# A change to a kernel

A Trainium2 kernel in Tile. Each change is traced through the code before it is run; then its result is given, and at the end why.

## The inputs

From the reference program:

~~~python
D_MODEL = 2048
BATCH = 1
SEQ = 256
DEPTH = 1
MIX_WIDTH = D_MODEL
DIFF_WIDTH = MIX_WIDTH // 2
MLA_WIDTH = MIX_WIDTH - DIFF_WIDTH
DIFF_HEAD_DIM = 64
DIFF_V_DIM = 2 * DIFF_HEAD_DIM
DIFF_HEADS = DIFF_WIDTH // DIFF_V_DIM
DIFF_ROT_DIM = DIFF_HEAD_DIM // 4
ROPE_THETA = 500000.0
LAMBDA_INIT_STD = 0.1
MLA_V_DIM = 128
MLA_HEADS = MLA_WIDTH // MLA_V_DIM
MLA_NOPE_DIM = 128
MLA_ROPE_DIM = 64
MLA_ROPE_THETA = 10000.0
Q_LORA_RANK = D_MODEL // 4
KV_LORA_RANK = D_MODEL // 8
D_FF = 4 * D_MODEL
Q_BLOCK = 128
NORM_EPS = 1e-6
N_MOD = 6
DIFF_Q_COLS = DIFF_HEADS * 2 * DIFF_HEAD_DIM
DIFF_K_COLS = DIFF_HEADS * 2 * DIFF_HEAD_DIM
DIFF_V_COLS = DIFF_HEADS * DIFF_V_DIM
IN_COLS = DIFF_Q_COLS + DIFF_K_COLS + DIFF_V_COLS + Q_LORA_RANK + KV_LORA_RANK + MLA_ROPE_DIM
kernel_name = "hybrid_diffattn_mla_sqrelu_adaln_encoder"
~~~

The reference program's inputs, by name, type and shape:

~~~text
x: float32 [1, 256, 2048]
c: float32 [1, 2048]
positions: int32 [1, 256]
w_ada: float32 [1, 2048, 12288]
b_ada: float32 [1, 12288]
g_norm_mix: float32 [1, 2048]
w_in: float32 [1, 2048, 3904]
lambda_q1: float32 [1, 64]
lambda_k1: float32 [1, 64]
lambda_q2: float32 [1, 64]
lambda_k2: float32 [1, 64]
g_diff_sub: float32 [1, 128]
g_q_a: float32 [1, 512]
w_q_b: float32 [1, 512, 1536]
g_kv_a: float32 [1, 256]
w_kv_b: float32 [1, 256, 2048]
w_out: float32 [1, 2048, 2048]
g_norm_ffn: float32 [1, 2048]
w_ff1: float32 [1, 2048, 8192]
w_ff2: float32 [1, 8192, 2048]
g_final: float32 [2048]
~~~

## The kernel

This version passes the check below. Parts that the changes do not touch are left out, as marked.

~~~python
from contextlib import ExitStack
import numpy as np
import concourse.bass as bass
import concourse.tile as tile
from concourse import mybir
from concourse.bass_isa import ReduceOp
from concourse.masks import make_identity
from concourse._compat import with_exitstack
F32 = mybir.dt.float32
F32R = mybir.dt.float32r
I32 = mybir.dt.int32
AF = mybir.ActivationFunctionType
ALU = mybir.AluOpType
AX = mybir.AxisListType
P = 128
D = 2048
S = 256
T = S // P
KT = D // P
H = 8
DH = 64
DV = 128
ROT = 16
RH = ROT // 2
QL = 512
KVL = 256
NOPE = 128
ROPE = 64
DFF = 8192
QK_COLS = 2 * H * DV
V_COLS = H * DV
LAT = QL + KVL + ROPE
IN_COLS = QK_COLS + V_COLS + LAT
EPS = 1e-6
LAMBDA_INIT = 0.8 - 0.6 * float(np.exp(-0.3 * 0))
GROUPS = ((0, 2), (2, 4), (6, 4), (10, 6))
ADA_AHEAD = 1.3
RAW_BUFS = 5
W_BUFS = 4
TWO_PI = 2.0 * np.pi
INV_2PI = float(np.float32(1.0 / TWO_PI))
RND = 12582912.0
PI_LO = float(np.nextafter(np.float32(np.pi), np.float32(0)))
HALF_PI_HI = float(np.float32(np.pi / 2))
HALF_PI_LO = float(np.float32(np.pi / 2 - HALF_PI_HI))
def _pieces():
    out, rest = [], TWO_PI
    for _ in range(3):
        m, e = np.frexp(rest)
        piece = float(np.ldexp(np.floor(m * 256.0) / 256.0, e))
        out.append(piece)
        rest -= piece
    out.append(float(np.float32(rest)))
    return out
PIECES = _pieces()
@with_exitstack
def encoder_layer(ctx: ExitStack, tc: tile.TileContext, x, c, positions, w_ada, b_ada, g_norm_mix, w_in,
# ... lines 58 to 60 left out
    v, s, g, pe, sy = nc.vector, nc.scalar, nc.gpsimd, nc.tensor, nc.sync
    def kview(w):
        return w.rearrange("(kt p) n -> p kt n", p=P)
    w_ada_v, w_in_v, w_q_v, w_kv_v = kview(w_ada), kview(w_in), kview(w_q_b), kview(w_kv_b)
    w_out_v, w_ff1_v, w_ff2_v = kview(w_out), kview(w_ff1), kview(w_ff2)
    const = ctx.enter_context(tc.tile_pool(name="const", bufs=1))
    wp = ctx.enter_context(tc.tile_pool(name="wp", bufs=1))
    act = ctx.enter_context(tc.tile_pool(name="act", bufs=1))
    small = ctx.enter_context(tc.tile_pool(name="small", bufs=4))
    ps_stack = ctx.enter_context(ExitStack())
    psum = ps_stack.enter_context(tc.tile_pool(name="psum", bufs=4, space=bass.MemoryType.PSUM))
    cur = {"psum": psum, "mm": 4, "at": 4}
    def bank(name, tag="at"):
        return cur["psum"].tile([P, 512], F32, tag=tag, name=name, bufs=cur[tag])
    def raw_tile(shape, name):
        return wp.tile(shape, F32, tag="raw", name=name, bufs=RAW_BUFS)
    def split(shape, src, name):
        hi = wp.tile(shape, F32R, tag="hi", name=name + "_hi", bufs=W_BUFS)
        lo = wp.tile(shape, F32R, tag="lo", name=name + "_lo", bufs=W_BUFS)
        s.copy(hi, src)
        v.tensor_tensor(lo, src, hi.bitcast(F32), ALU.subtract)
        return hi, lo
    def rstd_of(ss, n, name, eps=EPS):
        w = ss.shape[-1]
        ms = small.tile([P, w], F32, tag=f"ms{w}", name=name + "_ms")
        v.tensor_scalar(ms, ss, 1.0 / n, eps, op0=ALU.mult, op1=ALU.add)
        r = small.tile([P, w], F32, tag=f"rs{w}", name=name + "_rs")
        g.tensor_tensor(r, ms, mhalf[:, 0:w], ALU.pow)
        return r
    def run(*streams):
        todo = [[0.0, i, w, it] for i, (w, it) in enumerate(streams)]
        while todo:
            todo.sort(key=lambda e: (e[0], e[1]))
            e = todo[0]
            try:
                e[0] += next(e[3]) / e[2]
            except StopIteration:
                todo.pop(0)
    def chain(*its):
        for it in its:
            yield from it
    ident = const.tile([P, P], F32, name="ident")
    make_identity(nc, ident)
    ones = const.tile([P, P], F32, name="ones")
    g.memset(ones, 1.0)
    mhalf = const.tile([P, 16], F32, name="mhalf")
    g.memset(mhalf, -0.5)
    def load_x(name):
        tiles = [act.tile([P, D], F32, tag=f"x{t}", name=f"{name}{t}") for t in range(T)]
        for t in range(T):
            sy.dma_start(tiles[t], x[t * P:(t + 1) * P, :])
        return tiles
    cols = const.tile([P, P], F32, name="cols")
    cs = const.tile([P, KT], F32, name="cs")
    bs1 = const.tile([P, KT], F32, name="bs1")
    gsub = const.tile([P, 1], F32, name="gsub")
    nlam = const.tile([P, 1], F32, name="nlam")
    NA = S + T * RH
    trig = const.tile([P, 2, NA], F32, name="trig")
    cosT, sinT = trig[:, 0, 0:S], trig[:, 1, 0:S]
    mf = const.tile([P, 2, KT], F32, name="mf")
    col = {}
    def ccol(nm, i=0, n=1):
        return cols[:, col[nm] + i:col[nm] + i + n]
    mix_stack = ctx.enter_context(ExitStack())
    proj_pool = mix_stack.enter_context(tc.tile_pool(name="proj", bufs=1))
    qk = [proj_pool.tile([P, QK_COLS], F32, tag=f"qk{t}", name=f"qk{t}") for t in range(T)]
    dv = [proj_pool.tile([P, V_COLS], F32, tag=f"dv{t}", name=f"dv{t}") for t in range(T)]
    lat = [proj_pool.tile([P, LAT], F32, tag=f"lat{t}", name=f"lat{t}") for t in range(T)]
    p1_stack = ctx.enter_context(ExitStack())
    p1 = p1_stack.enter_context(tc.tile_pool(name="p1", bufs=1))
    xt = load_x("x_in")
    stage = p1.tile([P, P], F32, name="stage")
    rows = 0
    for nm, src, n in (("c", c, 16), ("b_shift", b_ada[0:D], 16), ("b_scale", b_ada[D:2 * D], 16),
                       ("g_mix", g_norm_mix, 16), ("g_ffn", g_norm_ffn, 16),
                       ("g_q", g_q_a, 4), ("g_kv", g_kv_a, 2), ("g_sub", g_diff_sub, 1)):
        s.dma_start(stage[rows:rows + n, :], src.rearrange("(r p) -> r p", p=P))
        col[nm] = rows
        rows += n
    pst = bank("pst")
    pe.transpose(pst[:, 0:rows], stage[0:rows, :], ident[0:rows, 0:rows])
    v.tensor_copy(cols[:, 0:rows], pst[:, 0:rows])
    cexp = small.tile([P, KT], F32, tag="cexp", name="cexp", bufs=1)
    v.tensor_scalar(cexp, ccol("c", 0, 16), -1.0, 80.0, op0=ALU.mult, op1=ALU.min)
    s.activation(cexp, cexp, AF.Exp)
    v.tensor_scalar(cexp, cexp, 1.0, None, op0=ALU.add)
    v.reciprocal(cexp, cexp)
    v.tensor_tensor(cs, cexp, ccol("c", 0, 16), ALU.mult)
    cpad = p1.tile([P, KT, 32], F32, name="cpad")
    g.memset(cpad, 0.0)
    v.tensor_copy(cpad[:, :, 0], cs)
    v.tensor_scalar(bs1, ccol("b_scale", 0, 16), 1.0, None, op0=ALU.add)
    v.tensor_scalar(gsub, ccol("g_sub"), 1.0 - LAMBDA_INIT, None, op0=ALU.mult)
    def rotary_and_lambda():
        with tc.tile_pool(name="ang", bufs=1) as ap:
            cst = ap.tile([P, 16], F32, name="cst")
            s.dma_start(cst, consts)
            posi = ap.tile([P, S + T], I32, name="posi")
            s.dma_start(posi[:, 0:S], positions.partition_broadcast(P))
            s.dma_start(posi[:, S:S + T], positions.rearrange("(t p) -> p t", p=P))
            lamv = ap.tile([P, 4, DH], F32, name="lamv")
            for i, src in enumerate((lq1, lk1, lq2, lk2)):
                s.dma_start(lamv[:, i, :], src.partition_broadcast(P))
            lprod = ap.tile([P, 2, DH], F32, name="lprod")
            v.tensor_tensor(lprod[:, 0, :], lamv[:, 0, :], lamv[:, 1, :], ALU.mult)
            v.tensor_tensor(lprod[:, 1, :], lamv[:, 2, :], lamv[:, 3, :], ALU.mult)
            lsum = ap.tile([P, 2], F32, name="lsum")
            v.tensor_reduce(lsum, lprod, AX.X, ALU.add)
            s.activation(lsum, lsum, AF.Exp)
            v.tensor_tensor(nlam, lsum[:, 0:1], lsum[:, 1:2], ALU.subtract)
            v.tensor_scalar(nlam, nlam, LAMBDA_INIT, -1.0, op0=ALU.add, op1=ALU.mult)
            posf = ap.tile([P, S + T], F32, name="posf")
            v.tensor_copy(posf, posi)
            ang = ap.tile([P, NA], F32, name="ang")
# ... lines 176 to 179 left out
            kk = ap.tile([P, NA], F32, name="kk")
# ... lines 181 to 190 left out
            v.tensor_scalar(trig[:, 1, 0:S], trig[:, 1, 0:S], cst[:, 1:2], None, op0=ALU.mult)
    def block(w_view, k0, nk, c0, w, lhs_hi, lhs_lo, name, evac, lk0=None):
        lk0 = k0 if lk0 is None else lk0
        nh = [(0, w // 2), (w // 2, w - w // 2)]
        ps = None
        for k in range(0, nk, 2):
            raw = raw_tile([P, 2, w], f"{name}_r{k}")
            sy.dma_start(raw, w_view[:, k0 + k:k0 + k + 2, c0:c0 + w])
            wt = [split([P, w], raw[:, i, :], f"{name}_w{k + i}") for i in range(2)]
            if ps is None:
                ps = [[bank(f"{name}_p{t}{j}", "mm") for j in range(2)] for t in range(T)]
            first, last = k == 0, k + 2 >= nk
            order = [(t, i) for t in range(T) for i in range(2)] if last else \
                [(t, i) for i in range(2) for t in range(T)]
            for t, i in order:
                hi, lo = wt[i]
                sl = slice(t * P, (t + 1) * P)
                for li, (lhs, rhs) in enumerate(((lhs_hi, hi), (lhs_hi, lo), (lhs_lo, hi))):
                    for j, (n0, nw) in enumerate(nh):
                        pe.matmul(ps[t][j][:, 0:nw], lhsT=lhs[(lk0 + k + i) // 8][:, (lk0 + k + i) % 8, sl], rhs=rhs[:, n0:n0 + nw],
                                  start=(first and i == 0 and li == 0), stop=(last and i == 1 and li == 2))
            if last:
                for t in range(T):
                    for j, (n0, nw) in enumerate(nh):
                        evac(t, j, n0, nw, ps[t][j][:, 0:nw])
            yield 5.2 * w / 1024
    def ada_cols(which, k0, nk, name, hold):
        w = nk * P
        pg = bank(name + "_pg", "at")
# ... lines 220 to 229 left out
        ev = small.tile([P, 512], F32, tag="tmp", name=name + "_ev", bufs=2)
        s.copy(ev[:, 0:w], pg[:, 0:w])
        hold.append(ev)
    def ada_group(gi):
        k0, nk = GROUPS[gi]
        while nk > 0:
            n = min(nk, 4)
            yield from ada_part(k0, n)
            k0, nk = k0 + n, nk - n
    def ada_part(k0, nk):
        hold = []
# ... lines 241 to 248 left out
        md = small.tile([P, 16], F32, tag="md", name=f"md{gi}", bufs=2)
# ... lines 250 to 252 left out
        for i in range(nk):
            xk = xnT[(k0 + i) // 8][:, (k0 + i) % 8, :]
            v.tensor_scalar(xk, xk, md[:, i:i + 1], md[:, nk + i:nk + i + 1],
                            op0=ALU.mult, op1=ALU.add)
        for i in range(0, nk, 2):
            hf, k = divmod(k0 + i, 8)
            sl = slice(k, k + 2)
            s.copy(hT_hi[hf][:, sl, :], xnT[hf][:, sl, :])
            v.tensor_tensor(hT_lo[hf][:, sl, :], xnT[hf][:, sl, :], hT_hi[hf][:, sl, :].bitcast(F32), ALU.subtract)
    def ada_acc(which, half, name, done):
        acc = act.tile([P, 1024], F32, tag="adah", name=f"{name}{half}", bufs=1)
        c0 = which * D + half * 1024
        g.memset(acc, 0.0)
        sy.dma_start(acc[0:1, :], b_ada[c0:c0 + 1024].unsqueeze(0))
        for k in range(0, KT, 2):
            raw = raw_tile([P, 2, 1024], f"{name}{half}_r{k}")
            sy.dma_start(raw, w_ada_v[:, k:k + 2, c0:c0 + 1024])
            for i in range(2):
                v.scalar_tensor_tensor(acc, raw[:, i, :], cs[:, k + i:k + i + 1], acc, op0=ALU.mult, op1=ALU.add)
            yield 1.0
        done(acc, half)
    def ada_gate(which, gate, name):
        def done(acc, half):
            for j in range(2):
                g.partition_all_reduce(gate[:, half * 1024 + j * 512:half * 1024 + (j + 1) * 512],
                                       acc[:, j * 512:(j + 1) * 512], P, ReduceOp.add)
        for half in range(2):
            yield from ada_acc(which, half, name, done)
    def ada_ffn(which, row, name):
        def done(acc, half):
            pcf = bank(f"{name}{half}_pc")
            for k in range(8):
                pe.matmul(pcf[:, k:k + 1], lhsT=acc[:, k * P:(k + 1) * P], rhs=ones[:, 0:1], start=True, stop=True)
            dst = mf[:, row, half * 8:half * 8 + 8]
            if row == 0:
                v.tensor_scalar(dst, pcf[:, 0:8], 1.0, None, op0=ALU.add)
                v.tensor_tensor(dst, dst, ccol("g_ffn", half * 8, 8), ALU.mult)
            else:
                v.tensor_copy(dst, pcf[:, 0:8])
        for half in range(2):
            yield from ada_acc(which, half, name, done)
    def pair(name, halves, dt=F32R):
        return [[act.tile([P, 8, S], dt, tag=f"h{hf}{part}", name=f"{name}{hf}{part}") for hf in halves]
                for part in range(2)]
    hT_hi, hT_lo = pair("hT", (0, 1))
    xnT = [act.tile([P, 8, S], F32, tag=f"n{hf}", name=f"xnT{hf}") for hf in range(2)]
    for t in range(T):
        ss = small.tile([P, 1], F32, tag="ss", name=f"ss{t}")
        s.activation(qk[t], xt[t], AF.Square, accum_out=ss)
        r = rstd_of(ss, D, f"mix{t}")
        v.tensor_scalar(qk[t], xt[t], r, None, op0=ALU.mult)
    for kp in range(0, KT, 2):
# ... lines 305 to 308 left out
        v.tensor_copy(xnT[kp // 8][:, kp % 8:kp % 8 + 2, :], pt.rearrange("p (k q) -> p k q", k=2))
    def in_block(gi, part):
        k0, nk = GROUPS[gi]
        c0, w, dst, d0 = ((QK_COLS + V_COLS, LAT, lat, 0), (2048, 1024, dv, 0), (0, 1024, qk, 0),
                          (1024, 1024, qk, 1024))[part]
        def evac(t, j, n0, nw, ps):
            dd = dst[t][:, d0 + n0:d0 + n0 + nw]
            if gi == 0:
                s.copy(dd, ps)
            else:
                v.tensor_tensor(dd, ps, dd, ALU.add)
        return block(w_in_v, k0, nk, c0, w, hT_hi, hT_lo, f"in{gi}_{c0}", evac)
    NG = len(GROUPS)
    run((1.0, ada_group(0)))
    rotary_and_lambda()
    for gi in range(NG - 1):
        k0, nk = GROUPS[gi]
        na = 2 * GROUPS[gi + 1][1]
        run((10.3 * nk, chain(*[in_block(gi, p_) for p_ in range(4)])), (na * ADA_AHEAD, ada_group(gi + 1)))
    p1_stack.close()
    at_stack = mix_stack
    at = at_stack.enter_context(tc.tile_pool(name="at", bufs=1))
    nq = QL // P
    nkv = KVL // P
    cq_hi, cq_lo = (act.tile([P, nq + nkv, S], F32R, tag=f"n{i}", name=f"cq{i}") for i in range(2))
    mla_f = act.tile([P, D], F32, tag="x0", name="mla_f")
    mla_r = act.tile([P, D], F32R, tag="x1", name="mla_r")
    kn = mla_f[:, 0:1024].rearrange("p (h q) -> p h q", h=4)
    vm = mla_f[:, 1024:2048].rearrange("p (t h e) -> p t h e", t=T, h=4)
    rw = mla_r.rearrange("p (x y k a b c) -> p x y k a b c", x=2, y=2, k=nq, a=2, b=2)
    krz = at.tile([P, 2, S], F32, name="krz")
    def rope_T(pt, name):
        t1 = small.tile([P, S], F32, tag="r1", name=name + "_r1", bufs=2)
        t2 = small.tile([P, S], F32, tag="r2", name=name + "_r2", bufs=2)
        v.tensor_tensor(t1, pt[:, 0:S], cosT, ALU.mult)
        v.tensor_tensor(t2, pt[:, S:2 * S], sinT, ALU.mult)
        return t1, t2
    def latent_prep():
        g.memset(krz, 0.0)
        kpd = []
        for t in range(T):
            for nm, o, n in (("q", 0, QL), ("kv", QL, KVL)):
                junk = small.tile([P, QL], F32, tag="tmp", name=f"junk{nm}{t}", bufs=2)
                ss = small.tile([P, 1], F32, tag="ss", name=f"ss{nm}{t}")
                s.activation(junk[:, 0:n], lat[t][:, o:o + n], AF.Square, accum_out=ss)
                r = rstd_of(ss, n, f"l{nm}{t}")
                v.tensor_scalar(lat[t][:, o:o + n], lat[t][:, o:o + n], r, None, op0=ALU.mult)
            kp_ = lat[t][:, QL + KVL:LAT]
            kd = at.tile([P, 4, DH], F32, tag="qr", name=f"kpd{t}", bufs=3)
            g.tensor_copy(kd[:, 0:2, :], kp_.unsqueeze(1).broadcast_to((P, 2, DH)))
            g.tensor_copy(kd[:, 2:4, 0:32], kp_[:, 32:64].unsqueeze(1).broadcast_to((P, 2, 32)))
            g.tensor_copy(kd[:, 2:4, 32:64], kp_[:, 0:32].unsqueeze(1).broadcast_to((P, 2, 32)))
            kpd.append(kd)
        for kp in range(0, nq + nkv, 2):
            pt = bank(f"lT{kp}")
            for i in range(2):
                for t in range(T):
                    pe.transpose(pt[:, i * S + t * P:i * S + (t + 1) * P], lat[t][:, (kp + i) * P:(kp + i + 1) * P],
                                 ident)
            for i in range(2):
                k = kp + i
                gc = ccol("g_q", k) if k < nq else ccol("g_kv", k - nq)
                s.activation(cq_hi[:, k, :], pt[:, i * S:(i + 1) * S], AF.Copy, scale=gc)
                v.scalar_tensor_tensor(cq_lo[:, k, :], pt[:, i * S:(i + 1) * S], gc, cq_hi[:, k, :].bitcast(F32),
                                       op0=ALU.mult, op1=ALU.subtract)
            yield 0.5
        pt = bank("krT")
        for o in range(2):
            for t in range(T):
                pe.transpose(pt[:, o * S + t * P:o * S + (t + 1) * P],
                             kpd[t][:, 2 * o:2 * o + 2, :].rearrange("p a b -> p (a b)"), ident)
        t1, t2 = rope_T(pt, "kr")
        v.tensor_tensor(krz[0:64, 0, :], t1[0:64, :], t2[0:64, :], ALU.add)
        v.tensor_tensor(krz[64:128, 1, :], t1[64:128, :], t2[64:128, :], ALU.add)
        yield 0.5
    def three(ps, pairs):
        m = len(pairs) * 3
        i = 0
        for (ah, al), (bh, bl) in pairs:
            for a_, b_ in ((ah, bh), (ah, bl), (al, bh)):
                pe.matmul(ps, lhsT=a_, rhs=b_, start=(i == 0), stop=(i == m - 1))
                i += 1
    def latent_kv(cg):
        raw = raw_tile([P, nkv, 1024], f"kv_r{cg}")
        sy.dma_start(raw, w_kv_v[:, :, cg * 1024:(cg + 1) * 1024])
        kvs = [split([P, 4, 256], raw[:, i, :].rearrange("p (h e) -> p h e", h=4), f"kv{cg}_{i}")
               for i in range(nkv)]
        for pr in range(2):
            pk = bank(f"pk{cg}{pr}")
            for i in range(2):
                hh = 2 * pr + i
                three(pk[:, i * S:(i + 1) * S],
                      [((kvs[k][0][:, hh, 0:P], kvs[k][1][:, hh, 0:P]), (cq_hi[:, nq + k, :], cq_lo[:, nq + k, :]))
                       for k in range(nkv)])
            s.copy(kn[:, 2 * pr:2 * pr + 2, :], pk.rearrange("p (h q) -> p h q", h=2))
            yield 1.3
        for t in range(T):
            pv = bank(f"pv{cg}{t}")
            tl = slice(t * P, (t + 1) * P)
            three(pv, [((cq_hi[:, nq + k, tl], cq_lo[:, nq + k, tl]),
                        (kvs[k][0][:, :, P:2 * P], kvs[k][1][:, :, P:2 * P])) for k in range(nkv)])
            s.copy(vm[:, t, :, :], pv.rearrange("p (h e) -> p h e", h=4))
            yield 1.3
    def latent_q(hp, hold):
        raw = raw_tile([P, nq, 384], f"q_r{hp}")
        sy.dma_start(raw, w_q_v[:, :, hp * 384:(hp + 1) * 384])
        qs = [split([P, 2, 2, 192], raw[:, 2 * i:2 * i + 2, :].rearrange("p k (h e) -> p k h e", h=2),
                    f"q{hp}_{i}") for i in range(2)]
        for part in range(2):
            for i in range(2):
                src = qs[i][part].bitcast(F32)
                for k in range(2):
                    s.copy(rw[:, part, 0, 2 * i + k].rearrange("p a b c -> p a (b c)"), src[:, k, :, NOPE:192])
                    for hf in range(2):
                        s.copy(rw[:, part, 1, 2 * i + k, :, 1 - hf, :],
                               src[:, k, :, NOPE + 32 * hf:NOPE + 32 * hf + 32])
        qn = at.tile([P, 2, S], F32, tag="qn", name=f"qn{hp}", bufs=2)
        pq = bank(f"pq{hp}")
        for i in range(2):
            three(pq[:, i * S:(i + 1) * S],
                  [((qs[k // 2][0][:, k % 2, i, 0:P], qs[k // 2][1][:, k % 2, i, 0:P]), (cq_hi[:, k, :], cq_lo[:, k, :]))
                   for k in range(nq)])
            yield 1.3
        s.copy(qn, pq.rearrange("p (h q) -> p h q", h=2))
        pr_ = bank(f"pr{hp}")
        for o in range(2):
            three(pr_[:, o * S:(o + 1) * S],
                  [((rw[:, 0, o, k].rearrange("p a b c -> p (a b c)"), rw[:, 1, o, k].rearrange("p a b c -> p (a b c)")),
                    (cq_hi[:, k, :], cq_lo[:, k, :])) for k in range(nq)])
            yield 1.3
        qr = at.tile([P, S], F32, tag="qr", name=f"qr{hp}", bufs=3)
        t1, t2 = rope_T(pr_, f"qr{hp}")
        v.tensor_tensor(qr, t1, t2, ALU.add)
        hold.append((qn, qr))
    def softmax_rows(sc, scale, p, sums, name):
        nm = small.tile([P, 2], F32, tag="nm", name=name + "_nm")
        v.tensor_reduce(nm, sc, AX.X, ALU.max, negate=True)
        v.tensor_scalar(nm, nm, scale, None, op0=ALU.mult)
        for i in range(2):
            s.activation(p[:, i, :], sc[:, i, :], AF.Exp, bias=nm[:, i:i + 1], scale=scale,
                         accum_out=sums[:, i:i + 1])
        v.reciprocal(sums, sums)
    def latent_head(h, qn, qr):
        i, hh = h % 2, h % 4
        sc = bank(f"ms{h}")
        for t in range(T):
            pe.matmul(sc[:, t * S:(t + 1) * S], lhsT=qn[:, i, t * P:(t + 1) * P], rhs=kn[:, hh, :],
                      start=True, stop=False)
            pe.matmul(sc[:, t * S:(t + 1) * S], lhsT=qr[:, t * P:(t + 1) * P], rhs=krz[:, i, :],
                      start=False, stop=True)
        yield 1.8
        p = p_buf()
        sums = small.tile([P, 2], F32, tag="sums", name=f"msum{h}")
        softmax_rows(sc.rearrange("p (t k) -> p t k", t=2), float((NOPE + ROPE) ** -0.5), p, sums, f"m{h}")
        for t in range(T):
            v.tensor_scalar(p[:, t, :], p[:, t, :], sums[:, t:t + 1], None, op0=ALU.mult)
        tp = bank(f"mtp{h}")
        for kt in range(T):
            for t in range(T):
                pe.transpose(tp[:, kt * S + t * P:kt * S + (t + 1) * P], p[:, t, kt * P:(kt + 1) * P], ident)
        pT = pT_buf()
        s.copy(pT, tp.rearrange("p (k q) -> p k q", k=2))
        yield 0.6
        po = bank(f"mo{h}")
        for kt in range(T):
            pe.matmul(po[:, 0:S], lhsT=vm[:, kt, hh, :], rhs=pT[:, kt, :], start=(kt == 0), stop=(kt == T - 1))
        s.copy(om_hi[0][:, h, :], po[:, 0:S])
        v.tensor_tensor(om_lo[0][:, h, :], po[:, 0:S], om_hi[0][:, h, :].bitcast(F32), ALU.subtract)
        yield 0.9
    def latent():
        for hp in range(H // 2):
            if hp % 2 == 0:
                yield from latent_kv(hp // 2)
            hold = []
            yield from latent_q(hp, hold)
            for i in range(2):
                yield from latent_head(2 * hp + i, *hold[0])
    def diff_rope():
        for t in range(T):
            gv = qk[t].rearrange("p (g e) -> p g e", e=DH)
            ng = 2 * 2 * H
            x1, x2 = gv[:, :, 0:RH], gv[:, :, RH:ROT]
            cb = trig[:, 0, S + t * RH:S + (t + 1) * RH].unsqueeze(1).broadcast_to((P, ng, RH))
            sb = trig[:, 1, S + t * RH:S + (t + 1) * RH].unsqueeze(1).broadcast_to((P, ng, RH))
            t1 = small.tile([P, ng, RH], F32, tag="r1", name=f"d1{t}", bufs=2)
            t2 = small.tile([P, ng, RH], F32, tag="r2", name=f"d2{t}", bufs=2)
            v.tensor_tensor(t1, x1, sb, ALU.mult)
            v.tensor_tensor(t2, x2, sb, ALU.mult)
            v.tensor_tensor(x1, x1, cb, ALU.mult)
            v.tensor_tensor(x2, x2, cb, ALU.mult)
            v.tensor_tensor(x1, x1, t2, ALU.subtract)
            v.tensor_tensor(x2, x2, t1, ALU.add)
            yield 0.1
    def diff_head(h):
        pt = bank(f"dT{h}")
        for o in range(2):
            for t in range(T):
                pe.transpose(pt[:, o * S + t * P:o * S + (t + 1) * P],
                             qk[t][:, o * 1024 + h * P:o * 1024 + (h + 1) * P], ident)
        qT = at.tile([P, S], F32, tag="qr", name=f"dqT{h}", bufs=3)
        s.copy(qT, pt[:, 0:S])
        z = kz[h % 2]
        s.copy(z[0:64, 0, :], pt[0:64, S:2 * S])
        v.tensor_copy(z[64:128, 1, :], pt[64:128, S:2 * S])
        yield 0.5
        tp = bank(f"dtp{h}")
        pT = pT_buf()
        for t in range(T):
            sc = bank(f"ds{h}{t}")
            pe.matmul(sc, lhsT=qT[:, t * P:(t + 1) * P], rhs=z.rearrange("p a b -> p (a b)"), start=True, stop=True)
            yield 0.9
            p = p_buf()
            sums = small.tile([P, 2], F32, tag="sums", name=f"dsum{h}{t}")
            softmax_rows(sc.rearrange("p (t k) -> p t k", t=2), float(DH ** -0.5), p, sums, f"d{h}{t}")
            v.tensor_tensor(sums[:, 1:2], sums[:, 1:2], nlam, ALU.mult)
            s.mul(p[:, 0, :], p[:, 0, :], sums[:, 0:1])
            v.scalar_tensor_tensor(p[:, 0, :], p[:, 1, :], sums[:, 1:2], p[:, 0, :], op0=ALU.mult, op1=ALU.add)
            for kt in range(T):
                pe.transpose(tp[:, kt * S + t * P:kt * S + (t + 1) * P], p[:, 0, kt * P:(kt + 1) * P], ident)
            yield 0.2
        s.copy(pT, tp.rearrange("p (k q) -> p k q", k=2))
        po = bank(f"do{h}")
        for t in range(T):
            for kt in range(T):
                pe.matmul(po[:, t * P:(t + 1) * P], lhsT=pT[:, kt, t * P:(t + 1) * P],
                          rhs=dv[kt][:, h * P:(h + 1) * P], start=(kt == 0), stop=(kt == T - 1))
        for t in range(T):
            v.tensor_scalar(qk[t][:, h * P:(h + 1) * P], po[:, t * P:(t + 1) * P], 2.0 ** -32, 2.0 ** 60,
                            op0=ALU.mult, op1=ALU.min)
        yield 0.9
    def diff_norm():
        for t in range(T):
            o_ = qk[t][:, 0:1024]
            sq = qk[t][:, 1024:2048]
            o3 = o_.rearrange("p (h e) -> p h e", e=P)
            v.tensor_scalar(o_, o_, -(2.0 ** 60), None, op0=ALU.max)
            s.activation(sq, o_, AF.Square)
            ss = small.tile([P, H], F32, tag="ss8", name=f"dss{t}")
            v.tensor_reduce(ss, sq.rearrange("p (h e) -> p h e", e=P), AX.X, ALU.add)
            r = rstd_of(ss, DV, f"dr{t}", eps=EPS * 2.0 ** -64)
            fin = small.tile([P, H], F32, tag="fin8", name=f"fin{t}")
            v.tensor_scalar(fin, ss, 2.0 ** 64, None, op0=ALU.is_lt)
            v.tensor_tensor(r, r, fin, ALU.mult)
            v.tensor_tensor(o3, o3, r.unsqueeze(2).broadcast_to((P, H, P)), ALU.mult)
            yield 0.1
        for hp in range(H // 2):
            pt = bank(f"oT{hp}")
            for i in range(2):
                for t in range(T):
                    h = 2 * hp + i
                    pe.transpose(pt[:, i * S + t * P:i * S + (t + 1) * P], qk[t][:, h * P:(h + 1) * P], ident)
            p3 = pt.rearrange("p (h q) -> p h q", h=2)
            hs = slice(2 * hp, 2 * hp + 2)
            s.activation(od_hi[0][:, hs, :], p3, AF.Copy, scale=gsub)
            v.scalar_tensor_tensor(od_lo[0][:, hs, :], p3, gsub, od_hi[0][:, hs, :].bitcast(F32),
                                   op0=ALU.mult, op1=ALU.subtract)
            yield 0.5
    def mixer_out(k0, lhs, name):
        def evac_for(n0):
            def evac(t, j, o, w, ps):
                sl = slice(n0 + o, n0 + o + w)
                tmp = small.tile([P, 512], F32, tag="tmp", name=f"{name}t{n0}{t}{j}", bufs=2)
                v.tensor_tensor(tmp, ps, gate_m[:, sl], ALU.mult)
                (g if k0 else v).tensor_tensor(xt[t][:, sl], xt[t][:, sl], tmp, ALU.add)
            return evac
        for n0 in (0, 1024):
            yield from block(w_out_v, k0, H, n0, 1024, *lhs, f"{name}{n0}", evac_for(n0), lk0=0)
    gate_m = act.tile([P, D], F32, tag="gate", name="gate_m")
    ada_m = chain(ada_gate(2, gate_m, "gate_m"), ada_ffn(4, 0, "scale_f"), ada_ffn(3, 1, "shift_f"))
    def take(it, n):
        for _ in range(n):
            r = next(it, None)
            if r is None:
                return
            yield r
    gl = NG - 1
    run((1.0, in_block(gl, 0)))
    run((1.0, latent_prep()), (4.0, in_block(gl, 1)))
    om_hi, om_lo = pair("om", (0,))
    lat_gen = latent()
    run((20.0, chain(in_block(gl, 2), in_block(gl, 3))), (10.0, take(lat_gen, 8)), (8.0, take(ada_m, 8)))
    asc = [act.tile([P, D], F32, tag=f"h1{i}", name=f"asc{i}") for i in range(2)]
    p_ring = [asc[0][:, i * 512:(i + 1) * 512].rearrange("p (a q) -> p a q", a=2) for i in range(4)]
    pT_ring = [asc[1][:, i * 512:(i + 1) * 512].rearrange("p (a q) -> p a q", a=2) for i in range(2)]
    kz = [asc[1][:, 1024 + i * 512:1024 + (i + 1) * 512].rearrange("p (a q) -> p a q", a=2) for i in range(2)]
    cnt = {"p": 0, "pT": 0}
    def p_buf():
        cnt["p"] += 1
        return p_ring[cnt["p"] % 4]
    def pT_buf():
        cnt["pT"] += 1
        return pT_ring[cnt["pT"] % 2]
    for z in kz:
        g.memset(z, 0.0)
    run((64.0, lat_gen), (52.0, chain(diff_rope(), *[diff_head(h) for h in range(H)])), (16.0, take(ada_m, 16)))
    xt = load_x("x_res")
    run((42.0, mixer_out(H, (om_hi, om_lo), "outm")), (12.0, take(ada_m, 12)))
    od_hi, od_lo = pair("od", (1,))
    run((1.0, diff_norm()))
    run((42.0, mixer_out(0, (od_hi, od_lo), "outd")), (12.0, ada_m))
    mix_stack.close()
    h2_hi, h2_lo = pair("h2", (0, 1))
    ff = ctx.enter_context(tc.tile_pool(name="ff", bufs=1))
    acc = [ff.tile([P, D], F32, name=f"acc{t}") for t in range(T)]
    for t in range(T):
        ss = small.tile([P, 1], F32, tag="ss", name=f"ssf{t}")
        s.activation(acc[t], xt[t], AF.Square, accum_out=ss)
        r = rstd_of(ss, D, f"ffn{t}")
        v.tensor_scalar(acc[t], xt[t], r, None, op0=ALU.mult)
    for k in range(KT):
        pt = bank(f"h2T{k}")
        for t in range(T):
            pe.transpose(pt[:, t * P:(t + 1) * P], acc[t][:, k * P:(k + 1) * P], ident)
        tmp = small.tile([P, S], F32, tag="r1", name=f"h2t{k}", bufs=2)
        v.tensor_scalar(tmp, pt[:, 0:S], mf[:, 0, k:k + 1], mf[:, 1, k:k + 1], op0=ALU.mult, op1=ALU.add)
# ... lines 624 to 626 left out
    cur["psum"] = ctx.enter_context(tc.tile_pool(name="psum2", bufs=2, space=bass.MemoryType.PSUM))
    cur["mm"], cur["at"] = 6, 2
    FC = 1024
    NCH = DFF // FC
    gate_f = act.tile([P, D], F32, tag="gate", name="gate_f")
    gfin = ff.tile([P, D], F32, name="gfin")
    ada_f = ada_gate(5, gate_f, "gate_f")
    def ff1(ci, hold):
        rl = ff.tile([P, T, FC], F32, tag="rl", name=f"rl{ci}", bufs=1)
        def evac(t, j, o, w, ps):
            s.activation(rl[:, t, o:o + w], ps, AF.Relu)
            v.tensor_tensor(rl[:, t, o:o + w], rl[:, t, o:o + w], rl[:, t, o:o + w], ALU.mult)
        yield from block(w_ff1_v, 0, KT, ci * FC, FC, h2_hi, h2_lo, f"f1_{ci}", evac)
        hold.append(rl)
    def ff_T(ci, rl):
        f_hi = act.tile([P, FC // P, S], F32R, tag="n0", name=f"fh{ci}")
        f_lo = act.tile([P, FC // P, S], F32R, tag="n1", name=f"fl{ci}")
        for kp in range(0, FC // P, 2):
            pt = bank(f"fT{ci}_{kp}")
            for i in range(2):
                for t in range(T):
                    pe.transpose(pt[:, i * S + t * P:i * S + (t + 1) * P], rl[:, t, (kp + i) * P:(kp + i + 1) * P], ident)
            p3 = pt.rearrange("p (k q) -> p k q", k=2)
            s.copy(f_hi[:, kp:kp + 2, :], p3)
            v.tensor_tensor(f_lo[:, kp:kp + 2, :], p3, f_hi[:, kp:kp + 2, :].bitcast(F32), ALU.subtract)
        return [f_hi], [f_lo]
    def ff2(ci, f_hi, f_lo, last):
        nks = FC // P
        def evac_for(n0):
            def evac(t, j, o, w, ps):
                sl = slice(n0 + o, n0 + o + w)
                if ci == 0:
                    s.copy(acc[t][:, sl], ps)
                elif not last:
                    v.tensor_tensor(acc[t][:, sl], ps, acc[t][:, sl], ALU.add)
                else:
                    v.tensor_tensor(acc[t][:, sl], ps, gate_f[:, sl], ALU.mult)
                    v.tensor_tensor(xt[t][:, sl], xt[t][:, sl], acc[t][:, sl], ALU.add)
            return evac
# ... lines 666 to 669 left out
        hold = []
# ... lines 671 to 683 left out
    for t in range(T):
        ss = small.tile([P, 1], F32, tag="ss", name=f"sso{t}")
        s.activation(acc[t], xt[t], AF.Square, accum_out=ss)
        r = rstd_of(ss, D, f"fin{t}")
        v.scalar_tensor_tensor(acc[t], xt[t], r, gfin, op0=ALU.mult, op1=ALU.mult)
        sy.dma_start(out[t * P:(t + 1) * P, :], acc[t])
_INS = ["x", "c", "positions", "w_ada", "b_ada", "g_norm_mix", "w_in", "lambda_q1", "lambda_k1", "lambda_q2",
        "lambda_k2", "g_diff_sub", "g_q_a", "w_q_b", "g_kv_a", "w_kv_b", "w_out", "g_norm_ffn", "w_ff1", "w_ff2",
        "g_final"]
def _consts():
    def inv(dim, theta):
        e = (np.arange(0, dim, 2).astype(np.float32) / np.float32(dim)).astype(np.float32)
        return (np.float32(1.0) / np.power(np.float32(theta), e).astype(np.float32)).astype(np.float32)
    t = np.zeros((P, 16), np.float32)
    t[:, 0] = np.tile(inv(ROPE, 10000.0), P // (ROPE // 2))
    t[:, 1] = np.where(np.arange(P) % ROPE < ROPE // 2, -1.0, 1.0)
    t[:, 2:2 + RH] = inv(ROT, 500000.0)[None, :]
    return t
def kernel(**inputs):
# ... lines 703 to 713 left out
    for name in _INS + ["consts"]:
        a = arrays[name]
        args.append(nc.dram_tensor(name, a.shape, mybir.dt.from_np(a.dtype), kind="ExternalInput").ap())
    args.append(nc.dram_tensor("out", (S, D), F32, kind="ExternalOutput").ap())
# ... lines 718 to 722 left out
~~~

## The check

Each version is built for the chip and then run in the instruction-level simulator with its race detector on. The run must end, and the outputs must be finite and agree with the reference within bounds. A version can fail by a data race, a semaphore race, a deadlock, NaN or inf, wrong values, a read of memory that it has not written, or a refusal by the build. The simulator fills memory that was never written with NaN and refuses most reads of bytes that still belong to an earlier tile. Tile gives a tile its slot at its first write; tiles of one tag take their slots in the order in which the code first writes them, while other ready work may be reordered; a deadlock over slots is found when the kernel is built. The race detector takes semaphore waits and drains, with what follows from them, as order. Queue order serves between TensorE's matmuls and transposes, except in the row-tile case below; on another engine it does not order a compute instruction's write after an earlier compute instruction's read, whatever the distance. It also counts as data races, when nothing orders them, two engines on one PSUM bank and 32-partition quadrant, reads included; two matmuls from different row tiles of one tiling mode into one bank and quadrant; and two Pool instructions in which different Q7 cores both read or both write the same 16 partitions, the cores being counted from each operand's start partition. A wait on an engine's compute instruction covers its earlier compute instructions. Most reads of SBUF or PSUM bytes last written under another tensor's name are refused, padding included.

## Change 1, to the kernel above

~~~diff
--- before.py
+++ after.py
@@ -1,4 +1,4 @@
-from contextlib import ExitStack
+from contextlib import ExitStack, nullcontext
 import numpy as np
 import concourse.bass as bass
 import concourse.tile as tile
@@ -37,6 +37,8 @@
 ADA_AHEAD = 1.3
 RAW_BUFS = 5
 W_BUFS = 4
+GATE_PE = True
+HP = True
 TWO_PI = 2.0 * np.pi
 INV_2PI = float(np.float32(1.0 / TWO_PI))
 RND = 12582912.0
@@ -147,7 +149,7 @@
     v.tensor_scalar(cexp, cexp, 1.0, None, op0=ALU.add)
     v.reciprocal(cexp, cexp)
     v.tensor_tensor(cs, cexp, ccol("c", 0, 16), ALU.mult)
-    cpad = p1.tile([P, KT, 32], F32, name="cpad")
+    cpad = const.tile([P, KT, 32], F32, name="cpad")
     g.memset(cpad, 0.0)
     v.tensor_copy(cpad[:, :, 0], cs)
     v.tensor_scalar(bs1, ccol("b_scale", 0, 16), 1.0, None, op0=ALU.add)
@@ -271,6 +273,29 @@
                 v.scalar_tensor_tensor(acc, raw[:, i, :], cs[:, k + i:k + i + 1], acc, op0=ALU.mult, op1=ALU.add)
             yield 1.0
         done(acc, half)
+    def ada_gate_pe(which, gate, name):
+        for half in range(2):
+            acc = act.tile([P, 1024], F32, tag="adah", name=f"{name}{half}", bufs=1)
+            c0 = which * D + half * 1024
+            sy.dma_start(acc[0:1, :], b_ada[c0:c0 + 1024].unsqueeze(0))
+            pg = [bank(f"{name}{half}_pg{j}", "mm") for j in range(2)]
+            for k in range(0, KT, 2):
+                raw = raw_tile([P, 2, 1024], f"{name}{half}_r{k}")
+                sy.dma_start(raw, w_ada_v[:, k:k + 2, c0:c0 + 1024])
+                for i in range(2):
+                    q = (k + i) % 4
+                    for j in range(2):
+                        pe.matmul(pg[j][32 * q:32 * q + 32, :], lhsT=cpad[:, k + i, :],
+                                  rhs=raw[:, i, j * 512:(j + 1) * 512], start=(k + i < 4),
+                                  stop=(k + i >= KT - 4 and q > 0), tile_position=(0, 32 * q))
+                yield 1.0
+            for j in range(2):
+                pe.matmul(pg[j][0:32, :], lhsT=ident[0:1, 0:32], rhs=acc[0:1, j * 512:(j + 1) * 512],
+                          start=False, stop=True, tile_position=(0, 0))
+            for j in range(2):
+                s.copy(acc[:, j * 512:(j + 1) * 512], pg[j])
+                g.partition_all_reduce(gate[:, half * 1024 + j * 512:half * 1024 + (j + 1) * 512],
+                                       acc[:, j * 512:(j + 1) * 512], P, ReduceOp.add)
     def ada_gate(which, gate, name):
         def done(acc, half):
             for j in range(2):
@@ -333,8 +358,8 @@
     cq_hi, cq_lo = (act.tile([P, nq + nkv, S], F32R, tag=f"n{i}", name=f"cq{i}") for i in range(2))
     mla_f = act.tile([P, D], F32, tag="x0", name="mla_f")
     mla_r = act.tile([P, D], F32R, tag="x1", name="mla_r")
-    kn = mla_f[:, 0:1024].rearrange("p (h q) -> p h q", h=4)
-    vm = mla_f[:, 1024:2048].rearrange("p (t h e) -> p t h e", t=T, h=4)
+    kn = [mla_f[:, i * 512:(i + 1) * 512].rearrange("p (h q) -> p h q", h=2) for i in range(2)]
+    vm = [mla_f[:, 1024 + i * 512:1024 + (i + 1) * 512].rearrange("p (t h e) -> p t h e", t=T, h=2) for i in range(2)]
     rw = mla_r.rearrange("p (x y k a b c) -> p x y k a b c", x=2, y=2, k=nq, a=2, b=2)
     krz = at.tile([P, 2, S], F32, name="krz")
     def rope_T(pt, name):
@@ -354,7 +379,7 @@
                 r = rstd_of(ss, n, f"l{nm}{t}")
                 v.tensor_scalar(lat[t][:, o:o + n], lat[t][:, o:o + n], r, None, op0=ALU.mult)
             kp_ = lat[t][:, QL + KVL:LAT]
-            kd = at.tile([P, 4, DH], F32, tag="qr", name=f"kpd{t}", bufs=3)
+            kd = at.tile([P, 4, DH], F32, tag="dqT", name=f"kpd{t}", bufs=2)
             g.tensor_copy(kd[:, 0:2, :], kp_.unsqueeze(1).broadcast_to((P, 2, DH)))
             g.tensor_copy(kd[:, 2:4, 0:32], kp_[:, 32:64].unsqueeze(1).broadcast_to((P, 2, 32)))
             g.tensor_copy(kd[:, 2:4, 32:64], kp_[:, 0:32].unsqueeze(1).broadcast_to((P, 2, 32)))
@@ -388,27 +413,24 @@
             for a_, b_ in ((ah, bh), (ah, bl), (al, bh)):
                 pe.matmul(ps, lhsT=a_, rhs=b_, start=(i == 0), stop=(i == m - 1))
                 i += 1
-    def latent_kv(cg):
-        raw = raw_tile([P, nkv, 1024], f"kv_r{cg}")
-        sy.dma_start(raw, w_kv_v[:, :, cg * 1024:(cg + 1) * 1024])
-        kvs = [split([P, 4, 256], raw[:, i, :].rearrange("p (h e) -> p h e", h=4), f"kv{cg}_{i}")
-               for i in range(nkv)]
-        for pr in range(2):
-            pk = bank(f"pk{cg}{pr}")
-            for i in range(2):
-                hh = 2 * pr + i
-                three(pk[:, i * S:(i + 1) * S],
-                      [((kvs[k][0][:, hh, 0:P], kvs[k][1][:, hh, 0:P]), (cq_hi[:, nq + k, :], cq_lo[:, nq + k, :]))
-                       for k in range(nkv)])
-            s.copy(kn[:, 2 * pr:2 * pr + 2, :], pk.rearrange("p (h q) -> p h q", h=2))
-            yield 1.3
-        for t in range(T):
-            pv = bank(f"pv{cg}{t}")
+    def latent_kv(hp):
+        raw = raw_tile([P, nkv, 512], f"kv_r{hp}")
+        sy.dma_start(raw, w_kv_v[:, :, hp * 512:(hp + 1) * 512])
+        hi, lo = split([P, nkv, 2, 256], raw.rearrange("p k (h e) -> p k h e", h=2), f"kv{hp}")
+        pk = bank(f"pk{hp}")
+        for i in range(2):
+            three(pk[:, i * S:(i + 1) * S],
+                  [((hi[:, k, i, 0:P], lo[:, k, i, 0:P]), (cq_hi[:, nq + k, :], cq_lo[:, nq + k, :]))
+                   for k in range(nkv)])
+        s.copy(kn[hp % 2], pk.rearrange("p (h q) -> p h q", h=2))
+        yield 1.3
+        pv = bank(f"pv{hp}")
+        for t in range(T):
             tl = slice(t * P, (t + 1) * P)
-            three(pv, [((cq_hi[:, nq + k, tl], cq_lo[:, nq + k, tl]),
-                        (kvs[k][0][:, :, P:2 * P], kvs[k][1][:, :, P:2 * P])) for k in range(nkv)])
-            s.copy(vm[:, t, :, :], pv.rearrange("p (h e) -> p h e", h=4))
-            yield 1.3
+            three(pv[:, t * S:(t + 1) * S], [((cq_hi[:, nq + k, tl], cq_lo[:, nq + k, tl]),
+                                              (hi[:, k, :, P:2 * P], lo[:, k, :, P:2 * P])) for k in range(nkv)])
+        s.copy(vm[hp % 2], pv.rearrange("p (t h e) -> p t h e", t=T, h=2))
+        yield 1.3
     def latent_q(hp, hold):
         raw = raw_tile([P, nq, 384], f"q_r{hp}")
         sy.dma_start(raw, w_q_v[:, :, hp * 384:(hp + 1) * 384])
@@ -436,7 +458,7 @@
                   [((rw[:, 0, o, k].rearrange("p a b c -> p (a b c)"), rw[:, 1, o, k].rearrange("p a b c -> p (a b c)")),
                     (cq_hi[:, k, :], cq_lo[:, k, :])) for k in range(nq)])
             yield 1.3
-        qr = at.tile([P, S], F32, tag="qr", name=f"qr{hp}", bufs=3)
+        qr = at.tile([P, S], F32, tag="qr", name=f"qr{hp}", bufs=2)
         t1, t2 = rope_T(pr_, f"qr{hp}")
         v.tensor_tensor(qr, t1, t2, ALU.add)
         hold.append((qn, qr))
@@ -448,41 +470,33 @@
             s.activation(p[:, i, :], sc[:, i, :], AF.Exp, bias=nm[:, i:i + 1], scale=scale,
                          accum_out=sums[:, i:i + 1])
         v.reciprocal(sums, sums)
-    def latent_head(h, qn, qr):
-        i, hh = h % 2, h % 4
-        sc = bank(f"ms{h}")
-        for t in range(T):
-            pe.matmul(sc[:, t * S:(t + 1) * S], lhsT=qn[:, i, t * P:(t + 1) * P], rhs=kn[:, hh, :],
-                      start=True, stop=False)
+    def latent_scores(h, qn, qr):
+        i = h % 2
+        kh = kn[h // 2 % 2][:, i, :]
+        sc = bank(f"ms{h}", "mm")
+        for t in range(T):
+            pe.matmul(sc[:, t * S:(t + 1) * S], lhsT=qn[:, i, t * P:(t + 1) * P], rhs=kh, start=True, stop=False)
             pe.matmul(sc[:, t * S:(t + 1) * S], lhsT=qr[:, t * P:(t + 1) * P], rhs=krz[:, i, :],
                       start=False, stop=True)
-        yield 1.8
         p = p_buf()
         sums = small.tile([P, 2], F32, tag="sums", name=f"msum{h}")
         softmax_rows(sc.rearrange("p (t k) -> p t k", t=2), float((NOPE + ROPE) ** -0.5), p, sums, f"m{h}")
         for t in range(T):
-            v.tensor_scalar(p[:, t, :], p[:, t, :], sums[:, t:t + 1], None, op0=ALU.mult)
+            s.mul(p[:, t, :], p[:, t, :], sums[:, t:t + 1])
+        return p
+    def latent_values(h, p):
         tp = bank(f"mtp{h}")
         for kt in range(T):
             for t in range(T):
                 pe.transpose(tp[:, kt * S + t * P:kt * S + (t + 1) * P], p[:, t, kt * P:(kt + 1) * P], ident)
         pT = pT_buf()
         s.copy(pT, tp.rearrange("p (k q) -> p k q", k=2))
-        yield 0.6
         po = bank(f"mo{h}")
         for kt in range(T):
-            pe.matmul(po[:, 0:S], lhsT=vm[:, kt, hh, :], rhs=pT[:, kt, :], start=(kt == 0), stop=(kt == T - 1))
+            pe.matmul(po[:, 0:S], lhsT=vm[h // 2 % 2][:, kt, h % 2, :], rhs=pT[:, kt, :],
+                      start=(kt == 0), stop=(kt == T - 1))
         s.copy(om_hi[0][:, h, :], po[:, 0:S])
         v.tensor_tensor(om_lo[0][:, h, :], po[:, 0:S], om_hi[0][:, h, :].bitcast(F32), ALU.subtract)
-        yield 0.9
-    def latent():
-        for hp in range(H // 2):
-            if hp % 2 == 0:
-                yield from latent_kv(hp // 2)
-            hold = []
-            yield from latent_q(hp, hold)
-            for i in range(2):
-                yield from latent_head(2 * hp + i, *hold[0])
     def diff_rope():
         for t in range(T):
             gv = qk[t].rearrange("p (g e) -> p g e", e=DH)
@@ -499,33 +513,37 @@
             v.tensor_tensor(x1, x1, t2, ALU.subtract)
             v.tensor_tensor(x2, x2, t1, ALU.add)
             yield 0.1
-    def diff_head(h):
+    def diff_heads_T(h):
         pt = bank(f"dT{h}")
         for o in range(2):
             for t in range(T):
                 pe.transpose(pt[:, o * S + t * P:o * S + (t + 1) * P],
                              qk[t][:, o * 1024 + h * P:o * 1024 + (h + 1) * P], ident)
-        qT = at.tile([P, S], F32, tag="qr", name=f"dqT{h}", bufs=3)
+        qT = at.tile([P, S], F32, tag="dqT", name=f"dqT{h}", bufs=2)
         s.copy(qT, pt[:, 0:S])
         z = kz[h % 2]
         s.copy(z[0:64, 0, :], pt[0:64, S:2 * S])
         v.tensor_copy(z[64:128, 1, :], pt[64:128, S:2 * S])
-        yield 0.5
-        tp = bank(f"dtp{h}")
-        pT = pT_buf()
-        for t in range(T):
-            sc = bank(f"ds{h}{t}")
+        return qT, z
+    def diff_scores(h, qT, z):
+        ps = []
+        for t in range(T):
+            sc = bank(f"ds{h}{t}", "mm")
             pe.matmul(sc, lhsT=qT[:, t * P:(t + 1) * P], rhs=z.rearrange("p a b -> p (a b)"), start=True, stop=True)
-            yield 0.9
             p = p_buf()
             sums = small.tile([P, 2], F32, tag="sums", name=f"dsum{h}{t}")
             softmax_rows(sc.rearrange("p (t k) -> p t k", t=2), float(DH ** -0.5), p, sums, f"d{h}{t}")
             v.tensor_tensor(sums[:, 1:2], sums[:, 1:2], nlam, ALU.mult)
             s.mul(p[:, 0, :], p[:, 0, :], sums[:, 0:1])
             v.scalar_tensor_tensor(p[:, 0, :], p[:, 1, :], sums[:, 1:2], p[:, 0, :], op0=ALU.mult, op1=ALU.add)
+            ps.append(p)
+        return ps
+    def diff_values(h, ps):
+        tp = bank(f"dtp{h}")
+        pT = pT_buf()
+        for t in range(T):
             for kt in range(T):
-                pe.transpose(tp[:, kt * S + t * P:kt * S + (t + 1) * P], p[:, 0, kt * P:(kt + 1) * P], ident)
-            yield 0.2
+                pe.transpose(tp[:, kt * S + t * P:kt * S + (t + 1) * P], ps[t][:, 0, kt * P:(kt + 1) * P], ident)
         s.copy(pT, tp.rearrange("p (k q) -> p k q", k=2))
         po = bank(f"do{h}")
         for t in range(T):
@@ -533,15 +551,13 @@
                 pe.matmul(po[:, t * P:(t + 1) * P], lhsT=pT[:, kt, t * P:(t + 1) * P],
                           rhs=dv[kt][:, h * P:(h + 1) * P], start=(kt == 0), stop=(kt == T - 1))
         for t in range(T):
-            v.tensor_scalar(qk[t][:, h * P:(h + 1) * P], po[:, t * P:(t + 1) * P], 2.0 ** -32, 2.0 ** 60,
-                            op0=ALU.mult, op1=ALU.min)
-        yield 0.9
+            s.mul(qk[t][:, h * P:(h + 1) * P], po[:, t * P:(t + 1) * P], 2.0 ** -32)
     def diff_norm():
         for t in range(T):
             o_ = qk[t][:, 0:1024]
             sq = qk[t][:, 1024:2048]
             o3 = o_.rearrange("p (h e) -> p h e", e=P)
-            v.tensor_scalar(o_, o_, -(2.0 ** 60), None, op0=ALU.max)
+            v.tensor_scalar(o_, o_, 2.0 ** 60, -(2.0 ** 60), op0=ALU.min, op1=ALU.max)
             s.activation(sq, o_, AF.Square)
             ss = small.tile([P, H], F32, tag="ss8", name=f"dss{t}")
             v.tensor_reduce(ss, sq.rearrange("p (h e) -> p h e", e=P), AX.X, ALU.add)
@@ -574,7 +590,7 @@
         for n0 in (0, 1024):
             yield from block(w_out_v, k0, H, n0, 1024, *lhs, f"{name}{n0}", evac_for(n0), lk0=0)
     gate_m = act.tile([P, D], F32, tag="gate", name="gate_m")
-    ada_m = chain(ada_gate(2, gate_m, "gate_m"), ada_ffn(4, 0, "scale_f"), ada_ffn(3, 1, "shift_f"))
+    ada_m = chain((ada_gate_pe if GATE_PE else ada_gate)(2, gate_m, "gate_m"), ada_ffn(4, 0, "scale_f"), ada_ffn(3, 1, "shift_f"))
     def take(it, n):
         for _ in range(n):
             r = next(it, None)
@@ -585,22 +601,49 @@
     run((1.0, in_block(gl, 0)))
     run((1.0, latent_prep()), (4.0, in_block(gl, 1)))
     om_hi, om_lo = pair("om", (0,))
-    lat_gen = latent()
-    run((20.0, chain(in_block(gl, 2), in_block(gl, 3))), (10.0, take(lat_gen, 8)), (8.0, take(ada_m, 8)))
+    hold = []
+    run((20.0, chain(in_block(gl, 2), in_block(gl, 3))), (8.0, chain(latent_kv(0), latent_q(0, hold))),
+        (8.0, take(ada_m, 8)))
     asc = [act.tile([P, D], F32, tag=f"h1{i}", name=f"asc{i}") for i in range(2)]
-    p_ring = [asc[0][:, i * 512:(i + 1) * 512].rearrange("p (a q) -> p a q", a=2) for i in range(4)]
-    pT_ring = [asc[1][:, i * 512:(i + 1) * 512].rearrange("p (a q) -> p a q", a=2) for i in range(2)]
+    p_ring = [asc[i // 4][:, i % 4 * 512:(i % 4 + 1) * 512].rearrange("p (a q) -> p a q", a=2) for i in range(6)]
     kz = [asc[1][:, 1024 + i * 512:1024 + (i + 1) * 512].rearrange("p (a q) -> p a q", a=2) for i in range(2)]
     cnt = {"p": 0, "pT": 0}
     def p_buf():
         cnt["p"] += 1
-        return p_ring[cnt["p"] % 4]
+        return p_ring[cnt["p"] % 6]
     def pT_buf():
         cnt["pT"] += 1
-        return pT_ring[cnt["pT"] % 2]
+        return at.tile([P, 2, S], F32, tag="pT", name=f"pT{cnt['pT']}", bufs=2)
     for z in kz:
         g.memset(z, 0.0)
-    run((64.0, lat_gen), (52.0, chain(diff_rope(), *[diff_head(h) for h in range(H)])), (16.0, take(ada_m, 16)))
+    def hp(it):
+        it = iter(it)
+        while True:
+            with tc.high_priority() if HP else nullcontext():
+                r = next(it, None)
+            if r is None:
+                return
+            yield r
+    def attention():
+        lp = dp = None
+        for i in range(H + 1):
+            if i < H:
+                if i % 2 == 0 and i > 0:
+                    yield from latent_kv(i // 2)
+                    yield from latent_q(i // 2, hold)
+                lp_n = latent_scores(i, *hold[i // 2])
+                yield 1.8
+                dp_n = diff_scores(i, *diff_heads_T(i))
+                yield 2.0
+            if i > 0:
+                latent_values(i - 1, lp)
+                yield 1.5
+                diff_values(i - 1, dp)
+                yield 1.5
+            if i < H:
+                lp, dp = lp_n, dp_n
+    run((1.0, diff_rope()))
+    run((100.0, hp(attention())), (30.0, take(ada_m, 28)))
     xt = load_x("x_res")
     run((42.0, mixer_out(H, (om_hi, om_lo), "outm")), (12.0, take(ada_m, 12)))
     od_hi, od_lo = pair("od", (1,))
~~~

### Trace

1. The hunks in order.
- Import of `nullcontext`; constants `GATE_PE = True`, `HP = True`.
- `cpad` moves from pool `p1` to `const`: 16*32*4 = 2048 B per partition.
- New `ada_gate_pe`: one `adah` tile, two PSUM banks of tag `mm`, eight `raw` tiles per half, 32-column tile positions.
- `kn`, `vm` become lists of two views of `mla_f`.
- `kpd` goes to tag `dqT` (2 bufs); `qr` drops from 3 to 2 bufs; `dqT{h}` joins tag `dqT`.
- `latent_kv` works per head pair: raw [P,2,512], one split, banks `pk`, `pv`.
- Heads split into scores and values; score banks move to tag `mm`; the diff output is evacuated by ScalarE.
- `diff_norm` does min and max together.
- `ada_m` starts with `ada_gate_pe`; the run over blocks 2 and 3 gets new streams.
- `p_ring` has 6 slices, `pT` becomes a pool tile, `attention` is driven under high priority.

2. `cpad` in `const`. It is written by `g.memset(cpad, 0.0)` and `v.tensor_copy(cpad[:, :, 0], cs)` before any use, and now lives past `p1_stack.close()`, which the new gate needs. Closed.

3. Arithmetic of `ada_gate_pe`. For k+i = 0..3, q = 0..3 and `start=(k + i < 4)` is true once per quadrant. A `first_mm` clears only the bank's quadrants that the output touches, as the Trainium skill's PSUM page states, so four groups in four quadrants of one bank do not disturb each other. Middle trip k+i = 9: q = 1, accumulate. Last: 12..15, with stop for q > 0 only. The bias matmul then adds `acc[0:1]` times `ident[0:1, 0:32]`, which is 1 only in column 0, so row 0 gains the bias. Rows 0, 32, 64, 96 hold the partial sums and the others 0; the all-reduce over 128 rows gives the gate.

4. Is unwritten `acc` read? Only row 0 is read, after its DMA; `s.copy(acc[:, ...], pg[j])` then fills all 128 rows before the reduce. Operands are F32 from SBUF into 512 fp32 columns, one bank. The row start is 0 for both the K=128 and the K=1 matmul. Values and legality look sound.

5. Space, because pools grow. Bytes per partition, small tiles padded to 32:
- const: 512+512+64+512+64+64+32+32+2176+128+2048 = 6144.
- wp: 5*8192 + 8*4096 = 73728.
- act: x 16384, h 32768, n 16384, adah 4096, gate 8192 = 77824.
- small: tmp 4096, r1 and r2 4096, ten small tags 1280, cexp 64 = 9536.
- proj: 16384+8192+6656 = 31232.
- at: krz 2048, qn 4096, qr 2048, dqT 2048, pT 4096 = 14336.
The sum is 212800 against about 208 KiB. It fits with very little to spare on the printed tiles; left-out lines might add to it, and that is not guessed at.

6. PSUM slots of tag `mm`. `cur = {"psum": psum, "mm": 4, "at": 4}` gives 4 slots. `block` writes 4 at k=0, `[bank(f"{name}_p{t}{j}", "mm") for j in range(2)] for t in range(T)`, and holds them until `evac` after its last k. `ada_gate_pe` wants 2 more in the same run. Can these wait harmlessly? The matmuls into `pg` would be blocked until the block's evacuation, and other ready work may pass them. That alone is no cycle; it depends on whether the block can finish.

7. What the blocked gate holds. Each gate step loads `raw = raw_tile([P, 2, 1024], ...)`, and its slot is released only after the matmuls into `pg[0]` and `pg[1]`. `RAW_BUFS = 5`, shared with the block and the latent stream. How many gate raws come before the block's last raw?
   Weights: block 5.2/20 = 0.26 per step, latent 1.3/8 = 0.1625, gate 1.0/8 = 0.125. Group 3 is (10, 6), so `in_block(gl, 2)` has k = 0, 2, 4: raws B0, B2, B4.
   - t=0: block, B0, next 0.26; latent, K0, next 0.1625; gate, A0, next 0.125.
   - 0.125: gate A2, next 0.25.
   - 0.1625: latent `pv`, next 0.325.
   - 0.25: gate A4, next 0.375.
   - 0.26: block B2, next 0.52.
   - 0.325: latent Q0, next 0.4875.
   - 0.375: gate A6, next 0.5.
   - 0.4875: latent, next 0.65.
   - 0.5: gate A8, next 0.625.
   - 0.52: block B4, which would finish and evacuate.

8. Slots of tag `raw`, in that code order B0 K0 A0 A2 A4 B2 Q0 A6 A8 B4. The first five fill all slots. B0 and K0 are freed by their splits and go to B2 and Q0. B2 and Q0 are freed likewise and go to A6 and A8. Now the five slots hold A0, A2, A4, A6, A8. B4 needs one of them.

9. The cycle. A0 is freed only when `pe.matmul(pg[j][32 * q:32 * q + 32, :], ...)` has run. `pg` needs an `mm` slot. All four belong to `in_block(gl, 2)`, whose matmuls for k=4 need B4. B4 needs a raw slot. Could `pg` get a slot first by reordering? First writes of a tag follow code order and the block's four come at t=0, ahead of `pg`. Could B4 precede A8? Same tag, code order A8 then B4. Could an older `mm` bank help? `in_block(gl, 1)` has ended, and its slots are the very four now reused. The cycle holds on every schedule.

10. Did the old version have it? The old `ada_acc` read raws with VectorE into SBUF, with no PSUM slot, so its raws always drained. That difference is the new edge.

11. Remaining places, briefly. `latent_q` fills `hold[0]`, `hold[1]`, ... and `hold[i // 2]` matches. Values of pair 0 (head 1, at i=2) come after `latent_kv(1)`, which writes `kn[1]`, `vm[1]`; head 1 reads `vm[0]`, intact until `latent_kv(2)` at i=4, where `values(3)` reads `vm[1]`. The p ring takes 3 buffers per head: head i and head i+1 use 6, and values of i precede scores of i+2. Ring slices 4 and 5 are `asc[1]` columns 0:1024; `kz` sits at 1024:2048, disjoint. ScalarE reads PSUM and writes SBUF, which is legal; the clamp at 2^60 is only moved.

12. Weighing. The arithmetic, the operand rules and the printed space sum give no fault; space is tight. The slot cycle of `mm` and `raw` in the run over blocks 2 and 3 follows from printed numbers alone and is certain, so the build is expected to find a deadlock there.

Verdict before the run: it deadlocks (chance of passing: 4 in 100).

### Result

The version deadlocked.

~~~text
DeadlockException: Deadlock detected!
Tile asc1_2064 (needed by I-2065, InstMemset from kernel.py::618) is waiting for a slot of tag 'h11' of pool 'act' (bufs=1); all of that tag's slots are held by hT11_128.
Tile gate_m1_2103 (needed by I-2104, InstDMACopy from kernel.py::280) is waiting for a slot of tag 'adah' of pool 'act' (bufs=1); all of that tag's slots are held by gate_m0_1723.
Tile gate_m0_pg0_1725 (needed by I-1729, InstMatmult from kernel.py::288) is waiting for a slot of tag 'mm' of pool 'psum' (bufs=4); all of that tag's slots are held by in3_0_p00_1675, in3_0_p01_1676, in3_0_p10_1677, in3_0_p11_1678.
Tile x_res0_3220 (needed by I-3222, InstDMACopy from kernel.py::113) is waiting for a slot of tag 'x0' of pool 'act' (bufs=1); all of that tag's slots are held by mla_f_1360.
Tile x_res1_3221 (needed by I-3223, InstDMACopy from kernel.py::113) is waiting for a slot of tag 'x1' of pool 'act' (bufs=1); all of that tag's slots are held by mla_r_1361.
Tile in3_0_r4_1865 (needed by I-1866, InstDMACopy from kernel.py::200) is waiting for a slot of tag 'raw' of pool 'wp' (bufs=5); all of that tag's slots are held by gate_m0_r0_1727, gate_m0_r2_1733, gate_m0_r4_1753, gate_m0_r6_1841, gate_m0_r8_1859.
If the tiles on a line above must be live at the same time, raise bufs= for their tag or give some of them another tag.
  line 761, in kernel: with _tile.TileContext(nc) as tc:
~~~

## Trying a fix

Step 9 found this fault: `gate_m0_pg0` waits for an `mm` slot held by the four `in3_0_p..` banks, whose `in3_0_r4` waits for a `raw` slot held by `gate_m0_r0` to `r8`. The gate's banks must come from a tag that the block never holds.

~~~diff
--- before.py
+++ after.py
@@ -279,5 +279,5 @@
             c0 = which * D + half * 1024
             sy.dma_start(acc[0:1, :], b_ada[c0:c0 + 1024].unsqueeze(0))
-            pg = [bank(f"{name}{half}_pg{j}", "mm") for j in range(2)]
+            pg = [bank(f"{name}{half}_pg{j}", "at") for j in range(2)]
             for k in range(0, KT, 2):
                 raw = raw_tile([P, 2, 1024], f"{name}{half}_r{k}")
~~~

The gate's matmuls no longer wait for the block, so its raws drain and `in3_0_r4` gets a slot. The new risk is tag `at`: two of its four slots stay held through a gate half. The latent and attention streams then have two, and each evacuates a bank without needing a third. A second fault could lie in the K=1 bias matmul or the high-priority section, neither of which the failed build settled. Chance of passing: 80 in 100.

The patched version passed the check.

The run confirms that the cycle is gone and that the TensorE gate and the high-priority attention pass together; the patched version was not run on a chip. The patch cures the fault. It gives up two of the four `at` banks while a gate half runs. The cause's "must come from a tag" is too strong: by the count of steps 7 and 8, `take(ada_m, 4)` in that run would hold only four raws and leave the fifth slot to the block. That variant was not run.

## Why change 1 failed

The deciding rule is Tile's, as the check and the message give it: a slot is free only after its tile's readers have run, and tiles of one tag are first written in code order. A stream whose matmuls wait for a bank therefore also keeps its input slots. Before the change, `ada_acc` drained each raw with `v.scalar_tensor_tensor(acc, raw[:, i, :], ...)` into SBUF and needed no PSUM slot for it.

On a chip. The build stops while the instructions are being ordered, so no program exists and nothing reaches a chip.

The trace in hindsight. The forecast was right. Steps 6 to 9 decided it, and step 10 names the edge that the change added. These steps hold.

Step 5's doubt over space is settled, since the patched version keeps the same SBUF pools, tags and sizes and passed. It also ran the arithmetic of `ada_gate_pe` in steps 3 and 4, now with its banks in tag `at`, and the attention schedule of step 11 with high priority. No finding rested on left-out lines.

To carry over. When a stream interleaved with others begins to accumulate in a PSUM tag that another stream holds to its end, count the shared input slots it can occupy while blocked, following the order in which the code writes the tiles (here set by the weights of `run`), and check that the holder can still get its last input.
